# A change to a kernel

A Trainium2 kernel in Tile for eight cores. Each change is traced through the code before it is run; then its result is given, and at the end why.

## The inputs

From the reference program:

~~~python
D_MODEL = 1024
BATCH = 1
SEQ = 4096
DEPTH = 1
CHUNK = 64
N_LEFT_CHUNKS = 8
BAND = (N_LEFT_CHUNKS + 1) * CHUNK
MIX_WIDTH = D_MODEL
ATTN_WIDTH = MIX_WIDTH // 2
HEAD_DIM = 64
N_HEADS = ATTN_WIDTH // HEAD_DIM
REL_CLIP = 256
POOL_WIDTH = MIX_WIDTH - ATTN_WIDTH
POOL_WINDOWS = (2, 4, 8, 16)
N_POOL_GROUPS = len(POOL_WINDOWS)
POOL_GROUP = POOL_WIDTH // N_POOL_GROUPS
IN_WIDTH = 3 * ATTN_WIDTH + POOL_WIDTH + MIX_WIDTH
EPS = 1e-6
NEG_INF = -1e30
kernel_name = "hybrid_chunk_attn_pool_block"
_drawn_inputs = setup_float32
def setup_float32(seed: int = 0) -> dict:
    key = jax.random.key(0)
    ks = jax.random.split(key, 12)
    f32 = jnp.float32
    x = jax.random.normal(ks[0], (BATCH, SEQ, D_MODEL), f32)
    c = jax.random.normal(ks[1], (BATCH, D_MODEL), f32)
    norm_g = 1.0 + 0.02 * jax.random.normal(ks[2], (DEPTH, D_MODEL), f32)
    w_ada = 0.5 * D_MODEL ** -0.5 * jax.random.normal(ks[3], (DEPTH, D_MODEL, 3 * D_MODEL), f32)
    b_ada = 0.02 * jax.random.normal(ks[4], (DEPTH, 3 * D_MODEL), f32)
    w_in = D_MODEL ** -0.5 * jax.random.normal(ks[5], (DEPTH, D_MODEL, IN_WIDTH), f32)
    q_norm_g = 1.0 + 0.02 * jax.random.normal(ks[6], (DEPTH, HEAD_DIM), f32)
    k_norm_g = 1.0 + 0.02 * jax.random.normal(ks[7], (DEPTH, HEAD_DIM), f32)
    rel_bias = 0.5 * jax.random.normal(ks[8], (DEPTH, N_HEADS, 2 * REL_CLIP + 1), f32)
    w_pool = POOL_GROUP ** -0.5 * jax.random.normal(ks[9], (DEPTH, N_POOL_GROUPS, POOL_GROUP, POOL_GROUP), f32)
    pool_scale = 1.0 + 0.02 * jax.random.normal(ks[10], (DEPTH, POOL_WIDTH), f32)
    w_out = MIX_WIDTH ** -0.5 * jax.random.normal(ks[11], (DEPTH, MIX_WIDTH, D_MODEL), f32)
    return {"x": x, "c": c, "norm_g": norm_g, "w_ada": w_ada, "b_ada": b_ada,
            "w_in": w_in, "q_norm_g": q_norm_g, "k_norm_g": k_norm_g,
            "rel_bias": rel_bias, "w_pool": w_pool, "pool_scale": pool_scale,
            "w_out": w_out}
def setup_float32(seed=0):
    import zlib
    import numpy as np
    out = dict(_drawn_inputs(seed))
    spreads = {}
    factors = {'norm_g': 7.117,
     'b_ada': 3.612,
     'q_norm_g': 8.0,
     'k_norm_g': 8.0,
     'rel_bias': 6.399,
     'pool_scale': 8.0}
    for name, (base, spread) in spreads.items():
        noise = np.random.default_rng([zlib.crc32(name.encode()), seed]).standard_normal(out[name].shape)
        drawn = base * np.exp(spread * noise) if base else spread * noise
        out[name] = __import__('jax').numpy.asarray(drawn.astype(out[name].dtype))
    for name, factor in factors.items():
        out[name] = (out[name] * factor).astype(out[name].dtype)
    return out
def setup_inputs():
    return {k: jnp.asarray(v).astype(jnp.bfloat16) for k, v in setup_float32(0).items()}
~~~

## The kernel

This version passes the check below.

~~~python
import ml_dtypes
import numpy as np
import concourse.bass as bass
from concourse import mybir
from concourse.libnrt import (
    PhysicalAddress,
    get_dma_mask_from_physical,
    logical_to_physical_core_id,
)
from concourse.masks import make_identity
BF = mybir.dt.bfloat16
F32 = mybir.dt.float32
ACT = mybir.ActivationFunctionType
ALU = mybir.AluOpType
AX = mybir.AxisListType
POOL = mybir.EngineType.Pool
SP = mybir.EngineType.SP
N_ARMS = 512
WINDOWS = (2, 4, 8, 16)
EPS = 1e-6
MASKED = -1e30
def input_shard_spec():
    every = ("core_a", "core_b", "hbm")
    return {
        "x": (None, every, None),
        "w_ada": (None, None, every),
        "b_ada": (None, every),
    }
def _band_tables():
    s = np.arange(128)[:, None]
    t = np.arange(128)[None, :]
    t16 = np.arange(16)[None, :]
    body = np.zeros((128, 4, 128), np.float32)
    first = np.zeros((128, 4, 128), np.float32)
    prev = np.zeros((128, 4, 16), np.float32)
    for g, w in enumerate(WINDOWS):
        inside = (s <= t) & (s > t - w)
        body[:, g] = inside / w - (s == t)
        first[:, g] = inside / np.minimum(t + 1, w) - (s == t)
        prev[:, g] = ((s - 128) > (t16 - w)) / w
    flat = lambda a: a.reshape(128, -1)
    ordinary = np.concatenate([flat(body), flat(prev), np.zeros((128, 2))], axis=1)
    rank0 = np.concatenate(
        [flat(first), flat(prev) * 0, np.full((128, 2), MASKED)], axis=1
    )
    per_rank = np.stack([rank0] + [ordinary] * 7)
    return per_rank.astype(ml_dtypes.bfloat16), ordinary.astype(ml_dtypes.bfloat16)
def _targets(arm):
    rank = arm.logical % 8
    base = arm.logical - rank
    phys = [
        logical_to_physical_core_id(base + r, arm.node_id_4 & 1, trn_type="TRN2")
        for r in range(8)
    ]
    return rank, phys
def _engines(phys, src, dst):
    return get_dma_mask_from_physical(phys[src], phys[dst])
def kernel(tc, ins, outs):
    nc = tc.nc
    out = outs[0]
    x, w_in, w_out = ins["x"], ins["w_in"], ins["w_out"]
    per_rank_np, ordinary_np = _band_tables()
    per_rank_tab = nc.inline_tensor(per_rank_np, name="band_first")
    ordinary_tab = nc.inline_tensor(ordinary_np, name="band_rest")
    gate_dram = nc.dram_tensor("gate_row", [8, 128], F32)
    ext_dram = nc.dram_tensor("bias_ext", [8, 768], BF)
    recv = {i: nc.dram_tensor(f"recv{i}", [8, 128, 1024], BF) for i in (2, 3)}
    arm_phys = [logical_to_physical_core_id(r, 0, trn_type="TRN2") for r in range(8)]
    into0 = sum(bin(_engines(arm_phys, r, 0)).count("1") for r in range(1, 8))
    from contextlib import ExitStack
    with ExitStack() as es:
        cst = es.enter_context(tc.tile_pool(name="cst", bufs=1))
        big = es.enter_context(tc.tile_pool(name="big", bufs=1))
        wk = es.enter_context(tc.tile_pool(name="wk", bufs=2))
        sm = es.enter_context(tc.tile_pool(name="sm", bufs=4))
        att = es.enter_context(tc.tile_pool(name="att", bufs=3))
        ps = es.enter_context(tc.psum_pool(name="ps", bufs=1))
        def bank(b, shape=(128, 512), dt=F32):
            return ps.tile(list(shape), dt, name=f"bank{b}", offset=2048 * b)
        PV = 5
        fil_banks = [4, 6, 7]
        def filt(keep=False):
            b = fil_banks.pop(0)
            if not keep:
                fil_banks.append(b)
            return bank(b)
        ident = cst.tile([128, 128], BF, name="ident")
        ident_f = cst.tile([24, 24], F32, name="ident_f")
        flip = cst.tile([128, 128], BF, name="flip")
        warm = cst.tile([128, 512], BF, name="warm")
        c_rows = cst.tile([8, 128], BF, name="c_rows")
        g_rows = cst.tile([8, 128], BF, name="g_rows")
        stage = cst.tile([8, 128], BF, name="stage")
        cz = cst.tile([128, 8, 9], BF, name="cz")
        gcol = cst.tile([128, 8], F32, name="gcol")
        flag = cst.tile([128, 1], F32, name="flag")
        cols = cst.tile([128, 8], F32, name="cols")
        wada = cst.tile([128, 8, 384], BF, name="wada", tag="wg")
        bada = cst.tile([3, 128], BF, name="bada")
        modrow = cst.tile([3, 128], F32, name="modrow")
        every = cst.tile([24, 128], F32, name="every")
        eps_t = cst.tile([128, 1], F32, name="eps_t")
        modc = cst.tile([128, 16], F32, name="modc")
        G = cst.tile([128, 8], F32, name="G")
        qg = cst.tile([128, 1], F32, name="qg")
        bandF = cst.tile([128, 578], BF, name="bandF")
        bandR = cst.tile([128, 578], BF, name="bandR")
        ext = cst.tile([8, 768], BF, name="ext")
        rb = cst.tile([8, 513], BF, name="rb")
        wpool = cst.tile([128, 4, 128], BF, name="wpool")
        xt = big.tile([128, 4, 1024], BF, name="xt")
        hT = big.tile([128, 8, 512], BF, name="hT")
        win = big.tile([128, 8, 3072], BF, name="win")
        recv_sb = {i: big.tile([128, 7, 1024], BF, name=f"recv_sb{i}") for i in (0, 1)}
        wout = big.tile([128, 8, 1024], BF, name="wout")
        kvo = big.tile([128, 2, 4, 512], BF, name="kvo")
        kvh = big.tile([128, 2, 4, 512], BF, name="kvh")
        qz = big.tile([128, 4, 2, 512], BF, name="qz")
        szT = big.tile([128, 8, 512], BF, name="szT")
        u = big.tile([128, 4, 512], BF, name="u")
        uh = big.tile([128, 512], BF, name="uh")
        yT = big.tile([128, 8, 512], BF, name="yT")
        bias = big.tile([128, 8, 640], BF, name="bias")
        kTo, vo = kvo[:, 0], kvo[:, 1]
        kTh, vh = kvh[:, 0], kvh[:, 1]
        es.enter_context(tc.manual_schedule())
        nc.scalar.dma_start(out=c_rows[:], in_=ins["c"][0].rearrange("(a p) -> a p", p=128))
        nc.scalar.dma_start(out=bada[:], in_=ins["b_ada"][0].rearrange("(a p) -> a p", p=128))
        nc.scalar.dma_start(out=g_rows[:], in_=ins["norm_g"][0].rearrange("(a p) -> a p", p=128))
        nc.scalar.dma_start(out=rb[:], in_=ins["rel_bias"][0])
        for half in range(2):
            nc.sync.dma_start(out=wada[:, half * 4:half * 4 + 4, :], in_=ins["w_ada"][0, half * 512:half * 512 + 512].rearrange("(k p) c -> p k c", p=128))
        for i in range(4):
            nc.sync.dma_start(out=xt[:, i, :], in_=x[0, i * 128:(i + 1) * 128, :])
        def load_win(c0, k, n, w=512):
            nc.sync.dma_start(
                out=win[:, k:k + n, c0:c0 + w],
                in_=w_in[0, k * 128:(k + n) * 128, c0:c0 + w].rearrange("(k p) c -> p k c", p=128),
            )
        load_win(512, 0, 2)
        nc.vector.memset(warm[:], 0.0)
        nc.vector.memset(eps_t[:], EPS)
        nc.vector.memset(cz[:], 0.0)
        nc.vector.memset(uh[:], 0.0)
        warm_act = sm.tile([128, 1], F32, name="ss")
        nc.scalar.activation(out=warm_act[:], in_=eps_t[:], func=ACT.Sqrt)
        make_identity(nc, ident[:])
        nc.gpsimd.memset(ident_f[:], 0.0)
        make_identity(nc, ident_f[:], nomemset=True)
        shared = [every[:], kvh[:], uh[:]] + [recv[i][:, :, :] for i in (2, 3)] + [recv_sb[i][:] for i in (0, 1)]
        cc = es.enter_context(
            tc.collective(replica_groups=[list(range(8))], shared_outs=shared, sems=10)
        )
        s_mod, s_kv, s_u = cc.sems[0], cc.sems[1], cc.sems[2]
        s_out = cc.sems[3:10]
        nc.gpsimd.memset(flip[:], 0.0)
        nc.gpsimd.affine_select(out=flip[:], in_=flip[:], compare_op=ALU.not_equal, fill=1.0, base=-127, pattern=[[1, 128]], channel_multiplier=1)
        nc.gpsimd.memset(qz[64:128, :, 0, :], 0.0)
        nc.gpsimd.memset(qz[0:64, :, 1, :], 0.0)
        def spin(n):
            w = bank(7)
            for _ in range(n):
                nc.tensor.matmul(w[:], lhsT=warm[:, 0:128], rhs=warm[:], start=True, stop=True)
        spin(6)
        pc = bank(4, (128, 1024), BF)
        nc.tensor.transpose(pc[:, 0:8], c_rows[:], ident[0:8, 0:8])
        for j in range(3):
            nc.vector.tensor_copy(out=cz[:, :, 4 * j], in_=pc[:, 0:8])
        spin(2)
        pm = bank(5)
        for k in range(8):
            for j in range(3):
                nc.tensor.matmul(pm[0:3, 0:128], lhsT=cz[:, k, 3 * j:3 * j + 3], rhs=wada[:, k, j * 128:(j + 1) * 128], start=k == 0 and j == 0, stop=k == 7 and j == 2)
        def rms_stats(i, eng):
            ss = sm.tile([128, 1], F32, name="ss2")
            junk = wk.tile([128, 1024], BF, name="junk", tag="jk")
            if eng == "act":
                nc.scalar.activation(out=junk[:], in_=xt[:, i, :], func=ACT.Square, accum_out=ss[:])
            else:
                nc.vector.tensor_tensor_reduce(out=junk[:], in0=xt[:, i, :], in1=xt[:, i, :], scale=1.0, scalar=0.0, op0=ALU.mult, op1=ALU.add, accum_out=ss[:])
            return ss
        def rms_root(ss):
            sd = sm.tile([128, 1], F32, name="sd")
            nc.scalar.activation(out=sd[:], in_=ss[:], func=ACT.Sqrt, scale=1.0 / 1024, bias=eps_t[:])
            return sd
        def rms_apply(i, sd):
            rs = sm.tile([128, 1], F32, name="rs")
            nc.vector.reciprocal(out=rs[:], in_=sd[:])
            xi = wk.tile([128, 1024], BF, name="xn", tag="xo", bufs=3)
            nc.vector.tensor_scalar(out=xi[:], in0=xt[:, i, :], scalar1=rs[:], scalar2=None, op0=ALU.mult)
            return xi
        xT = [bank(b, (128, 2, 512), BF) for b in range(4)]
        def rms_turn(i, xi):
            for k in range(8):
                nc.tensor.transpose(xT[k // 2][:, k % 2, i * 128:(i + 1) * 128], xi[:, k * 128:(k + 1) * 128], ident[:])
        sd0 = rms_root(rms_stats(0, "act"))
        nc.vector.tensor_tensor(out=modrow[:], in0=pm[0:3, 0:128], in1=bada[:], op=ALU.add)
        nc.vector.memset(win[0:1, 2, 512:513], 0.0)
        inc = cc.remote_dma_broadcast_einops(every[:], modrow[:], remote_sem=s_mod, repeat="R p f -> S (R p) f")
        load_win(512, 2, 2)
        load_win(512, 4, 2)
        load_win(512, 6, 2)
        pg = bank(4, (128, 1024), BF)
        nc.tensor.transpose(pg[:, 0:8], g_rows[:], ident[0:8, 0:8])
        ss1 = rms_stats(1, "dve")
        ss2 = rms_stats(2, "act")
        sd1 = rms_root(ss1)
        sd2 = rms_root(ss2)
        spin(2)
        rms_turn(0, rms_apply(0, sd0))
        rms_turn(1, rms_apply(1, sd1))
        nc.vector.tensor_copy(out=gcol[:], in_=pg[:, 0:8])
        sd3 = rms_root(rms_stats(3, "act"))
        rms_turn(2, rms_apply(2, sd2))
        xi = rms_apply(3, sd3)
        cc.wait_inc(s_mod, inc, acquire=[every[:]])
        pmc = bank(5)
        nc.tensor.transpose(pmc[:, 0:24], every[:], ident_f[:])
        nc.vector.scalar_tensor_tensor(out=G[:], in0=pmc[:, 8:16], scalar=1.0, in1=gcol[:], op0=ALU.add, op1=ALU.mult)
        nc.vector.tensor_copy(out=modc[:], in_=pmc[:, 0:16])
        rms_turn(3, xi)
        for k in range(8):
            src = xT[k // 2][:, k % 2, :]
            if k in (2, 3, 6, 7):
                nc.scalar.activation(out=hT[:, k, :], in_=src, func=ACT.Identity, scale=G[:, k:k + 1], bias=modc[:, k:k + 1])
            else:
                nc.vector.tensor_scalar(out=hT[:, k, :], in0=src, scalar1=G[:, k:k + 1], scalar2=modc[:, k:k + 1], op0=ALU.mult, op1=ALU.add)
        nc.sync.dma_start(out=gate_dram[:, :], in_=every[16:24, :])
        for k in range(0, 8, 4):
            load_win(1024, k, 4)
        nc.sync.dma_start(out=stage[0:4, :], in_=ins["pool_scale"][0].rearrange("(a p) -> a p", p=128))
        for row, name in ((4, "q_norm_g"), (5, "k_norm_g")):
            for half in range(2):
                nc.sync.dma_start(out=stage[row:row + 1, half * 64:(half + 1) * 64], in_=ins[name][:, :])
        nc.gpsimd.tensor_copy(out=ext[:, 0:383], in_=rb[:, 0:1].to_broadcast([8, 383]))
        nc.gpsimd.tensor_copy(out=ext[:, 383:767], in_=rb[:, 0:384])
        nc.gpsimd.memset(ext[:, 767:768], 0.0)
        nc.sync.dma_start(out=ext_dram[:, :], in_=ext[:])
        for k in range(0, 8, 4):
            load_win(0, k, 4)
        pid = nc.sync.partition_id()
        nc.sync.dma_start(out=bandF[:], in_=per_rank_tab[bass.ds(pid, 1), :, :].rearrange("a p c -> (a p) c"))
        nc.sync.dma_start(out=bias[:], in_=bass.AP(ext_dram, 0, [[1, 128], [768, 8], [1, 640]]))
        for k in range(0, 8, 4):
            load_win(1536, k, 4)
        gate_b = cst.tile([128, 1536], F32, name="gate_b", tag="wg")[:, 0:1024]
        nc.sync.dma_start(out=gate_b[:], in_=bass.AP(gate_dram, 0, [[0, 128], [1, 1024]]))
        for k in range(0, 8, 4):
            load_win(2048, k, 4)
        def rows_to_cols(tp, n, reverse, ms=range(4)):
            if not reverse:
                for m in ms:
                    nc.tensor.transpose(tp[:, m * 128:(m + 1) * 128], n[:, m * 128:(m + 1) * 128], ident[:])
                return tp
            for m in ms:
                nc.tensor.matmul(tp[:, m * 128:(m + 1) * 128], lhsT=n[:, m * 128:(m + 1) * 128], rhs=flip[:], start=True, stop=True)
            return tp
        def proj_rows(ps, i, c0, ks=range(8)):
            for k in ks:
                nc.tensor.matmul(ps, lhsT=hT[:, k, i * 128:(i + 1) * 128], rhs=win[:, k, c0:c0 + 512], start=k == 0, stop=k == 7)
        def norm_square(ps):
            sq = wk.tile([128, 512], F32, name="sq", tag="jk")
            nc.scalar.activation(out=sq[:], in_=ps, func=ACT.Square)
            return sq
        def norm_stats(sq):
            ss = sm.tile([128, 8], F32, name="hss")
            nc.vector.tensor_reduce(out=ss[:], in_=sq[:].rearrange("p (h d) -> p h d", d=64), axis=AX.X, op=ALU.add)
            sd = sm.tile([128, 8], F32, name="hsd")
            nc.scalar.activation(out=sd[:], in_=ss[:], func=ACT.Sqrt, scale=1.0 / 64, bias=eps_t[:])
            return sd
        def norm_apply(ps, sd):
            rs = sm.tile([128, 8], F32, name="hrs")
            nc.vector.reciprocal(out=rs[:], in_=sd[:])
            n = wk.tile([128, 512], BF, name="hn")
            nc.vector.tensor_tensor(
                out=n[:].rearrange("p (h d) -> p h d", d=64),
                in0=ps.rearrange("p (h d) -> p h d", d=64),
                in1=rs[:].unsqueeze(2).to_broadcast([128, 8, 64]),
                op=ALU.mult,
            )
            return n
        kp = [bank(4 + i) for i in range(4)]
        for k in range(8):
            for i in range(4):
                nc.tensor.matmul(kp[i][:], lhsT=hT[:, k, i * 128:(i + 1) * 128], rhs=win[:, k, 512:1024], start=k == 0, stop=k == 7)
        def k_out(i, n):
            tp = rows_to_cols(bank(4 + i, (128, 1024), BF), n, False)
            nc.vector.tensor_copy(out=kTo[:, :, i * 128:(i + 1) * 128], in_=tp[:, 0:512].rearrange("p (m t) -> p m t", m=4))
        def do_v(i):
            vp = bank(i)
            proj_rows(vp[:], i, 1024)
            nc.scalar.copy(out=vo[:, i, :], in_=vp[:])
        sd0 = norm_stats(norm_square(kp[0][:]))
        sq1 = norm_square(kp[1][:])
        do_sq2 = lambda: norm_square(kp[2][:])
        sd1 = norm_stats(sq1)
        n0 = norm_apply(kp[0][:], sd0)
        sd2 = norm_stats(do_sq2())
        n1 = norm_apply(kp[1][:], sd1)
        sd3 = norm_stats(norm_square(kp[3][:]))
        do_v(0)
        do_v(1)
        n2 = norm_apply(kp[2][:], sd2)
        k_out(0, n0)
        n3 = norm_apply(kp[3][:], sd3)
        do_v(2)
        k_out(1, n1)
        do_v(3)
        k_out(2, n2)
        k_out(3, n3)
        nc.vector.memset(wout[0:1, 0, 0:1], 0.0)
        def send_next(srcs, dst, sem):
            for arm in tc.SwitchCoreId([POOL], n=N_ARMS):
                rank, phys = _targets(arm)
                to, frm = (rank + 1) % 8, (rank - 1) % 8
                pa = PhysicalAddress.from_phys(phys[to])
                cc.remote_dma_fused([bass.RemoteDMATransfer(
                    dma_engine_mask=_engines(phys, rank, to), srcs=[srcs],
                    dsts=[bass.Dst(dst, rid=arm.pa.rid, pnc=pa.pnc, write_sem=sem.sem)])])
                cc.wait_inc(sem, bin(_engines(phys, frm, rank)).count("1"), acquire=[dst])
        nc.gpsimd.tensor_copy(out=flag[:], in_=bandF[:, 576:577])
        nc.gpsimd.memset(bias[64:128, :, 576:640], MASKED)
        nc.gpsimd.memset(bias[0:64, :, 0:64], MASKED)
        nc.gpsimd.tensor_scalar(out=bias[:, :, 0:128], in0=bias[:, :, 0:128], scalar1=flag[:], scalar2=None, op0=ALU.add)
        nc.gpsimd.tensor_scalar(out=gate_b[:], in0=gate_b[:], scalar1=0.5, scalar2=None, op0=ALU.mult)
        send_next(kvo[:], kvh[:], s_kv)
        nc.sync.dma_start(out=wout[:], in_=w_out[0].rearrange("(k p) c -> p k c", p=128))
        for k in range(0, 8, 4):
            load_win(2560, k, 4)
        nc.sync.dma_start(out=bandR[:], in_=ordinary_tab[:, :])
        nc.sync.dma_start(out=wpool[:], in_=ins["w_pool"][0].rearrange("g i o -> i g o"))
        pcol = bank(3, (128, 1024), BF)
        nc.tensor.transpose(pcol[:, 0:6], stage[0:6, :], ident[0:6, 0:6])
        nc.vector.tensor_copy(out=cols[:, 0:6], in_=pcol[:, 0:6])
        nc.vector.scalar_tensor_tensor(out=qg[:], in0=cols[:, 4:5], scalar=0.125, in1=cols[:, 5:6], op0=ALU.mult, op1=ALU.mult)
        def q_out(i, n):
            tp = rows_to_cols(bank(7 - i), n, True)
            for hh in range(2):
                ps64 = slice(hh * 64, (hh + 1) * 64)
                dst = qz[ps64, :, hh, i * 128:(i + 1) * 128]
                src = tp[ps64, 0:512].rearrange("p (m t) -> p m t", m=4)
                if hh == 0:
                    nc.vector.tensor_scalar(out=dst, in0=src, scalar1=qg[ps64, :], scalar2=None, op0=ALU.mult)
                else:
                    nc.scalar.activation(out=dst, in_=src, func=ACT.Copy, scale=qg[ps64, :])
        qp = {i: bank(7 - i) for i in (3, 2, 1, 0)}
        qs = lambda i: norm_stats(norm_square(qp[i][:]))
        proj_rows(qp[3][:], 3, 0)
        sd3 = qs(3)
        proj_rows(qp[2][:], 2, 0)
        n3 = norm_apply(qp[3][:], sd3)
        sd2 = qs(2)
        q_out(3, n3)
        proj_rows(qp[1][:], 1, 0)
        n2 = norm_apply(qp[2][:], sd2)
        sd1 = qs(1)
        q_out(2, n2)
        proj_rows(qp[0][:], 0, 0)
        n1 = norm_apply(qp[1][:], sd1)
        sd0 = qs(0)
        order = [(i, h) for i in (3, 2, 1, 0) for h in range(8)]
        negm, rsum, pvs, pts, ps_ = {}, {}, {}, {}, {}
        def scores(n):
            i, h = order[n]
            m, hh = divmod(h, 2)
            sps = bank(2 * (n % 2), (128, 1024))
            tok = slice(i * 128, (i + 1) * 128)
            if h == 0:
                negm[i] = sm.tile([128, 8], F32, name="negm")
                rsum[i] = sm.tile([128, 8], F32, name="rsum")
            nh = (4 - i) * 128
            nc.tensor.matmul(sps[:, 512 - nh:512], lhsT=qz[:, m, hh, tok], rhs=kTh[:, m, i * 128:512], start=True, stop=True)
            nc.tensor.matmul(sps[:, 512:512 + (i + 1) * 128], lhsT=qz[:, m, hh, tok], rhs=kTo[:, m, 0:(i + 1) * 128], start=True, stop=True)
            sp = att.tile([128, 640], F32, name="sp", bufs=2)
            nc.vector.tensor_tensor_reduce(
                out=sp[:], in0=sps[:, i * 128:i * 128 + 640], in1=bias[:, h, :], scale=-1.0, scalar=3.0e38,
                op0=ALU.add, op1=ALU.min, accum_out=negm[i][:, h:h + 1])
            if i > 0:
                t = 4 - i
                blk = bias[:, h, t * 128:(t + 1) * 128]
                nc.gpsimd.tensor_scalar(out=blk, in0=blk, scalar1=flag[:], scalar2=None, op0=ALU.add)
            p = att.tile([128, 640], BF, name="p")
            nc.scalar.activation(out=p[:], in_=sp[:], func=ACT.Exp, scale=-1.0, bias=negm[i][:, h:h + 1], accum_out=rsum[i][:, h:h + 1])
            ps_[n] = p
        def turn(n):
            p = ps_.pop(n)
            tp = bank(2 * (n % 2), (128, 1024), BF)
            for t in range(5):
                nc.tensor.transpose(tp[:, t * 128:(t + 1) * 128], p[:, t * 128:(t + 1) * 128], ident[:])
            pt = att.tile([128, 640], BF, name="pt", bufs=2)
            nc.vector.tensor_copy(out=pt[:], in_=tp[:, 0:640])
            pts[n] = pt
        def values(n):
            i, h = order[n]
            if h == 0:
                pvs[i] = bank(PV)
            pt = pts.pop(n)
            for t in range(5):
                w = i + t
                v = vh[:, w, h * 64:(h + 1) * 64] if w < 4 else vo[:, w - 4, h * 64:(h + 1) * 64]
                nc.tensor.matmul(pvs[i][:, h * 64:(h + 1) * 64], lhsT=pt[:, t * 128:(t + 1) * 128], rhs=v, start=t == 0, stop=t == 4)
        a_tiles = {}
        def normalise(i, h0, h1):
            if h0 == 0:
                a_tiles[i] = wk.tile([128, 512], BF, name="a")
            rinv = sm.tile([128, 8], F32, name="rinv")
            nc.vector.reciprocal(out=rinv[:, h0:h1], in_=rsum[i][:, h0:h1])
            nc.vector.tensor_tensor(
                out=a_tiles[i][:, h0 * 64:h1 * 64].rearrange("p (h d) -> p h d", d=64),
                in0=pvs[i][:, h0 * 64:h1 * 64].rearrange("p (h d) -> p h d", d=64),
                in1=rinv[:, h0:h1].unsqueeze(2).to_broadcast([128, h1 - h0, 64]), op=ALU.mult)
        def gated(i, m0, m1):
            tok = slice(i * 128, (i + 1) * 128)
            tp = rows_to_cols(filt(), a_tiles[i], True, range(m0, m1))
            nc.vector.tensor_tensor(
                out=yT[:, m0:m1, tok], in0=tp[:, m0 * 128:m1 * 128].rearrange("p (m t) -> p m t", t=128),
                in1=szT[:, m0:m1, tok], op=ALU.mult)
        later = []
        def flush():
            while later:
                later.pop(0)()
        def fill_u(i):
            ps_u = filt()
            for k in range(0, 8, 2):
                proj_rows(ps_u[:], i, 1536, range(k, k + 2))
                if k == 6:
                    nc.scalar.copy(out=u[:, i, :], in_=ps_u[:])
                yield 2
        def fill_z(g):
            zp = filt()
            c0 = 2048 + g * 128
            for k in range(8):
                nc.tensor.matmul(zp[:], lhsT=win[:, k, c0:c0 + 128], rhs=hT[:, k, :], start=k == 0, stop=k == 7)
                if k == 7:
                    t = wk.tile([128, 512], F32, name="t", tag="jk")
                    nc.scalar.activation(out=t[:], in_=zp[:], func=ACT.Tanh, scale=0.5)
                    later.append(lambda: nc.vector.scalar_tensor_tensor(out=szT[:, g, :], in0=t[:], scalar=1.0, in1=zp[:], op0=ALU.add, op1=ALU.mult))
                if k % 2:
                    yield 2
        mixes = {}
        def fill_mix(g):
            mp = filt()
            ch = slice(g * 128, (g + 1) * 128)
            for i in (3, 2, 1, 0):
                band = bandF if i == 0 else bandR
                before = uh[:, ch] if i == 0 else u[:, i - 1, ch]
                nc.tensor.matmul(mp[:, i * 128:(i + 1) * 128], lhsT=u[:, i, ch], rhs=band[:, g * 128:(g + 1) * 128], start=True, stop=False)
                nc.tensor.matmul(mp[:, i * 128:i * 128 + 16], lhsT=before, rhs=band[:, 512 + g * 16:512 + (g + 1) * 16], start=False, stop=True)
            mixes[g] = wk.tile([128, 512], BF, name="mix")
            nc.scalar.copy(out=mixes[g][:], in_=mp[:])
            yield 1.2
        def fill_pool(g):
            flush()
            yp = filt()
            nc.tensor.matmul(yp[:], lhsT=wpool[:, g, :], rhs=mixes[g][:], start=True, stop=True)
            nc.vector.scalar_tensor_tensor(out=yT[:, 4 + g, :], in0=yp[:], scalar=cols[:, g:g + 1], in1=szT[:, 4 + g, :], op0=ALU.mult, op1=ALU.mult)
            yield 1
        def deliver(i, o, cs, sem):
            tok = slice(i * 128, (i + 1) * 128)
            for arm in tc.SwitchCoreId([POOL, SP], n=N_ARMS):
                rank, phys = _targets(arm)
                if rank == 0:
                    nc.gpsimd.dma_start(out=out[0, tok, cs], in_=o[:, cs])
                    landed = recv[i][1:8, :, cs] if i in recv else recv_sb[i][:, :, cs]
                    cc.wait_inc(sem, into0, acquire=[landed])
                    dst = out[0].rearrange("(r j p) d -> j r p d", r=8, j=4)[i, 1:8, :, cs]
                    if i not in recv:
                        dst = dst.rearrange("r p d -> p r d")
                    nc.sync.dma_start(out=dst, in_=landed)
                else:
                    pa = PhysicalAddress.from_phys(phys[0])
                    there = recv[i][rank][:, cs] if i in recv else recv_sb[i][:, rank - 1, cs]
                    cc.remote_dma(there, o[:, cs], remote_sem=sem, pid=pa.pnc, routing_id=arm.pa.rid, dma_engine_mask=_engines(phys, rank, 0))
        def out_mm(po, i, half, ms, first, last):
            tok = slice(i * 128, (i + 1) * 128)
            for m in ms:
                nc.tensor.matmul(po[:], lhsT=yT[:, m, tok], rhs=wout[:, m, half * 512:(half + 1) * 512], start=first and m == ms[0], stop=last and m == ms[-1])
        def fill_out(i):
            o = wk.tile([128, 1024], BF, name="o", tag="xo", bufs=3)
            for half in range(2):
                cs = slice(half * 512, (half + 1) * 512)
                po = filt()
                out_mm(po, i, half, (4, 5), True, False)
                yield 2
                out_mm(po, i, half, (6, 7), False, False)
                yield 2
                out_mm(po, i, half, (0, 1), False, False)
                yield 2
                out_mm(po, i, half, (2, 3), False, True)
                def fin(po=po, cs=cs, half=half):
                    nc.vector.tensor_tensor(out=o[:, cs], in0=po[:], in1=xt[:, i, cs], op=ALU.add)
                    if half == 1:
                        deliver(i, o, slice(0, 1024), s_out[i])
                later.append(fin)
                yield 2
        last_po = []
        def fill_last():
            for half in range(2):
                last_po.append(filt(keep=True))
                out_mm(last_po[half], 0, half, (4, 5, 6, 7), True, False)
                yield 4
        def chain(*gens):
            for g in gens:
                yield from g
        pace = {3: 5.0, 2: 5.0, 1: 5.0, 0: 3.2}
        fillers = chain(
            fill_u(1), fill_u(0), *[fill_z(g) for g in range(5)], fill_mix(0),
            fill_z(5), fill_pool(0), fill_mix(1), fill_z(6), fill_pool(1), fill_mix(2),
            fill_z(7), fill_pool(2), fill_mix(3), fill_pool(3), fill_out(3), fill_out(2), fill_out(1), fill_last())
        scores(0)
        scores(1)
        u3 = bank(4)
        proj_rows(u3[:], 3, 1536)
        nc.scalar.copy(out=u[:, 3, :], in_=u3[:])
        send_next(u[112:128, 3, :], uh[112:128, :], s_u)
        q_out(1, n1)
        n0 = norm_apply(qp[0][:], sd0)
        for _ in fill_u(2):
            pass
        q_out(0, n0)
        wout_jobs = [(m, half) for m in range(8) for half in range(2)]
        spent, budget = 0.0, 0.0
        for n, (i, h) in enumerate(order):
            turn(n)
            if n > 0:
                values(n - 1)
            if n > 0 and h == 0:
                normalise(i + 1, 0, 8)
            flush()
            if h == (4 if i == 2 else 1) and i < 3:
                gated(i + 1, 0, 4)
            if n < 16:
                m, half = wout_jobs[n]
                w = wout[:, m, half * 512:(half + 1) * 512]
                nc.gpsimd.tensor_tensor(out=w, in0=w, in1=gate_b[:, half * 512:(half + 1) * 512], op=ALU.mult)
            if i == 0 and h == 5:
                normalise(0, 0, 4)
            if i == 0 and h == 6:
                gated(0, 0, 2)
            budget += pace[i]
            placed = n + 2 >= 32
            while spent < budget:
                if not placed and spent >= budget - pace[i] + 3.9:
                    scores(n + 2)
                    placed = True
                spent += next(fillers, 99)
            if not placed:
                scores(n + 2)
        for _ in fillers:
            pass
        flush()
        values(31)
        for half in range(2):
            out_mm(last_po[half], 0, half, (0, 1), False, False)
        normalise(0, 4, 8)
        gated(0, 2, 4)
        o = wk.tile([128, 1024], BF, name="o", tag="xo", bufs=3)
        for half in range(2):
            out_mm(last_po[half], 0, half, (2, 3), False, True)
            for b in range(2):
                cs = slice(half * 512 + b * 256, half * 512 + (b + 1) * 256)
                nc.vector.tensor_tensor(out=o[:, cs], in0=last_po[half][:, b * 256:(b + 1) * 256], in1=xt[:, 0, cs], op=ALU.add)
                deliver(0, o, cs, s_out[(0, 4, 5, 6)[2 * half + b]])
~~~

## The check

Each version is built for the chip and then run in the instruction-level simulator with its race detector on. The run must end, and the outputs must be finite and agree with the reference within bounds. A version can fail by a data race, a semaphore race, a deadlock, NaN or inf, wrong values, a read of memory that it has not written, or a refusal by the build. The simulator fills memory that was never written with NaN and refuses most reads of bytes that still belong to an earlier tile. Tile gives a tile its slot at its first write; tiles of one tag take their slots in the order in which the code first writes them, while other ready work may be reordered; a deadlock over slots is found when the kernel is built.

## Change 1, to the kernel above

~~~diff
--- before.py
+++ after.py
@@ -79,10 +79,19 @@
             return ps.tile(list(shape), dt, name=f"bank{b}", offset=2048 * b)
         PV = 5
         fil_banks = [4, 6, 7]
-        def filt(keep=False):
-            b = fil_banks.pop(0)
+        later, pending, holder = [], set(), [0]
+        def flush():
+            pending.clear()
+            while later:
+                later.pop(0)()
+        def filt(only=(4, 6, 7), keep=False):
+            b = next(b for b in fil_banks if b in only)
+            fil_banks.remove(b)
             if not keep:
                 fil_banks.append(b)
+            if b in pending:
+                flush()
+            holder[0] = b
             return bank(b)
         ident = cst.tile([128, 128], BF, name="ident")
         ident_f = cst.tile([24, 24], F32, name="ident_f")
@@ -350,12 +359,14 @@
         proj_rows(qp[2][:], 2, 0)
         n3 = norm_apply(qp[3][:], sd3)
         sd2 = qs(2)
+        proj_rows(qp[1][:], 1, 0, range(4))
         q_out(3, n3)
-        proj_rows(qp[1][:], 1, 0)
+        proj_rows(qp[1][:], 1, 0, range(4, 8))
         n2 = norm_apply(qp[2][:], sd2)
         sd1 = qs(1)
+        proj_rows(qp[0][:], 0, 0, range(4))
         q_out(2, n2)
-        proj_rows(qp[0][:], 0, 0)
+        proj_rows(qp[0][:], 0, 0, range(4, 8))
         n1 = norm_apply(qp[1][:], sd1)
         sd0 = qs(0)
         order = [(i, h) for i in (3, 2, 1, 0) for h in range(8)]
@@ -415,10 +426,6 @@
             nc.vector.tensor_tensor(
                 out=yT[:, m0:m1, tok], in0=tp[:, m0 * 128:m1 * 128].rearrange("p (m t) -> p m t", t=128),
                 in1=szT[:, m0:m1, tok], op=ALU.mult)
-        later = []
-        def flush():
-            while later:
-                later.pop(0)()
         def fill_u(i):
             ps_u = filt()
             for k in range(0, 8, 2):
@@ -426,20 +433,22 @@
                 if k == 6:
                     nc.scalar.copy(out=u[:, i, :], in_=ps_u[:])
                 yield 2
-        def fill_z(g):
-            zp = filt()
+        def fill_z(g, only=(4, 6, 7)):
+            zp = filt(only)
+            mine = holder[0]
             c0 = 2048 + g * 128
             for k in range(8):
                 nc.tensor.matmul(zp[:], lhsT=win[:, k, c0:c0 + 128], rhs=hT[:, k, :], start=k == 0, stop=k == 7)
                 if k == 7:
                     t = wk.tile([128, 512], F32, name="t", tag="jk")
                     nc.scalar.activation(out=t[:], in_=zp[:], func=ACT.Tanh, scale=0.5)
+                    pending.add(mine)
                     later.append(lambda: nc.vector.scalar_tensor_tensor(out=szT[:, g, :], in0=t[:], scalar=1.0, in1=zp[:], op0=ALU.add, op1=ALU.mult))
                 if k % 2:
                     yield 2
         mixes = {}
         def fill_mix(g):
-            mp = filt()
+            mp = filt((4,))
             ch = slice(g * 128, (g + 1) * 128)
             for i in (3, 2, 1, 0):
                 band = bandF if i == 0 else bandR
@@ -451,7 +460,7 @@
             yield 1.2
         def fill_pool(g):
             flush()
-            yp = filt()
+            yp = filt((4,))
             nc.tensor.matmul(yp[:], lhsT=wpool[:, g, :], rhs=mixes[g][:], start=True, stop=True)
             nc.vector.scalar_tensor_tensor(out=yT[:, 4 + g, :], in0=yp[:], scalar=cols[:, g:g + 1], in1=szT[:, 4 + g, :], op0=ALU.mult, op1=ALU.mult)
             yield 1
@@ -477,22 +486,20 @@
                 nc.tensor.matmul(po[:], lhsT=yT[:, m, tok], rhs=wout[:, m, half * 512:(half + 1) * 512], start=first and m == ms[0], stop=last and m == ms[-1])
         def fill_out(i):
             o = wk.tile([128, 1024], BF, name="o", tag="xo", bufs=3)
-            for half in range(2):
-                cs = slice(half * 512, (half + 1) * 512)
-                po = filt()
-                out_mm(po, i, half, (4, 5), True, False)
-                yield 2
-                out_mm(po, i, half, (6, 7), False, False)
-                yield 2
-                out_mm(po, i, half, (0, 1), False, False)
-                yield 2
-                out_mm(po, i, half, (2, 3), False, True)
-                def fin(po=po, cs=cs, half=half):
-                    nc.vector.tensor_tensor(out=o[:, cs], in0=po[:], in1=xt[:, i, cs], op=ALU.add)
-                    if half == 1:
-                        deliver(i, o, slice(0, 1024), s_out[i])
-                later.append(fin)
-                yield 2
+            po = [filt(), filt()]
+            for ms in ((4, 5), (6, 7), (0, 1), (2, 3)):
+                if ms == (0, 1):
+                    flush()
+                for half in range(2):
+                    cs = slice(half * 512, (half + 1) * 512)
+                    out_mm(po[half], i, half, ms, ms[0] == 4, ms[0] == 2)
+                    if ms[0] == 2:
+                        t = wk.tile([128, 512], F32, name="t", tag="jk")
+                        nc.scalar.copy(out=t[:], in_=po[half][:])
+                        nc.gpsimd.tensor_tensor(out=o[:, cs], in0=t[:], in1=xt[:, i, cs], op=ALU.add)
+                        if half == 1:
+                            deliver(i, o, slice(0, 1024), s_out[i])
+                    yield 2
         last_po = []
         def fill_last():
             for half in range(2):
@@ -502,21 +509,31 @@
         def chain(*gens):
             for g in gens:
                 yield from g
+        def weave(big, *small):
+            for n, cost in enumerate(big):
+                yield cost
+                if n % 2 == 0 and n // 2 < len(small):
+                    yield from small[n // 2]
         pace = {3: 5.0, 2: 5.0, 1: 5.0, 0: 3.2}
+        zb = (6, 7)
         fillers = chain(
-            fill_u(1), fill_u(0), *[fill_z(g) for g in range(5)], fill_mix(0),
-            fill_z(5), fill_pool(0), fill_mix(1), fill_z(6), fill_pool(1), fill_mix(2),
-            fill_z(7), fill_pool(2), fill_mix(3), fill_pool(3), fill_out(3), fill_out(2), fill_out(1), fill_last())
+            fill_u(1), fill_u(0), *[fill_z(g) for g in range(4)],
+            weave(fill_z(4, zb), fill_mix(0)),
+            weave(fill_z(5, zb), fill_pool(0), fill_mix(1)),
+            weave(fill_z(6, zb), fill_pool(1), fill_mix(2)),
+            weave(fill_z(7, zb), fill_pool(2), fill_mix(3)),
+            fill_pool(3), fill_out(3), fill_out(2), fill_out(1), fill_last())
         scores(0)
         scores(1)
         u3 = bank(4)
         proj_rows(u3[:], 3, 1536)
-        nc.scalar.copy(out=u[:, 3, :], in_=u3[:])
+        nc.vector.tensor_copy(out=u[:, 3, :], in_=u3[:])
         send_next(u[112:128, 3, :], uh[112:128, :], s_u)
         q_out(1, n1)
         n0 = norm_apply(qp[0][:], sd0)
-        for _ in fill_u(2):
-            pass
+        u2 = bank(5)
+        proj_rows(u2[:], 2, 1536)
+        nc.scalar.copy(out=u[:, 2, :], in_=u2[:])
         q_out(0, n0)
         wout_jobs = [(m, half) for m in range(8) for half in range(2)]
         spent, budget = 0.0, 0.0
~~~

### Trace

1. The hunks, in order.
   - `filt` gains `only`, `pending` and `holder`; `later` and `flush` move up. Banks 4, 6, 7.
   - Q projections for i=1 and i=0 are split into k 0..3 and k 4..7 around `q_out(3)` and `q_out(2)`. Banks 6, 7 and 4, 5.
   - `fill_z` takes `only`, records its bank and adds it to `pending`. Tag `jk`.
   - `fill_mix` and `fill_pool` are pinned to bank 4.
   - `fill_out` holds two banks, drains by ScalarE into `t` (tag `jk`, bufs 2), adds on GpSimd into `o` (tag `xo`), and delivers inline.
   - `weave` interleaves small generators inside `fill_z`.
   - The u3 copy moves to VectorE; u2 uses bank 5 explicitly.

2. Q split. `qp = {i: bank(7 - i)}` gives qp3 bank 4, qp2 bank 5, qp1 bank 6, qp0 bank 7. `q_out(3, n3)` takes `bank(7 - 3)` = 4. Does a start in bank 4 clear an open group in bank 6? The Trainium skill's PSUM page says `first_mm` clears only the 2 KiB bank holding the output. The open group of qp1 is in 6, so its bits stay. `q_out(2)` uses bank 5 while qp0 is open in 7. In `proj_rows` the flags are `start=k == 0, stop=k == 7`, right across the split. Tiles of different banks have different tags. This closes.

3. Are qp tiles allocated before use in the order of first writes? qp1 is first written before q_out(3)'s bank 4 tile; these are separate tags. The bank 4 tile needs qp3 released: its last reader is `n3 = norm_apply(...)`, emitted before `q_out(3)`. Bank 5: `n2` precedes `q_out(2)`. Bank 6: `q_out(1, n1)` comes after `n1`. Bank 7: `n0` precedes `q_out(0)`.

4. u3 and u2. `u3 = bank(4)` follows q_out(3)'s tile, whose readers are emitted already. `nc.vector.tensor_copy(out=u[:, 3, :], in_=u3[:])` reads PSUM and writes bf16 SBUF, legal. `send_next(u[112:128, 3, :]...)` follows it; Tile tracks the read. `u2 = bank(5)` follows q_out(2)'s bank 5 tile, whose readers precede. PV is bank 5: `pvs[3] = bank(PV)` is first written in `values(0)`, after u2's ScalarE copy in code. Previously fill_u(2) used filt, rotating the list: first call took 4, leaving [6,7,4]. Now the list starts [4,6,7] at the loop.
   Next filt is fill_u(1) on bank 4: the prior tile there is u3, read by VectorE already. fill_u(0) takes 6 (prior q_out(1) tile), then fill_z(0) takes 7 (q_out(0) tile). All prior readers are emitted. No race.

5. Walk of filt. List after u1, u0: [7,4,6]. z0:7, z1:4, z2:6, z3:7, with `gated(3)` inserting filt calls elsewhere. `gated(i+1)` runs at i=2,h=4; i=1,h=1; i=0,h=1. When a bank is rotated to one with a pending `later` closure reading zp, `flush()` runs before `bank(b)`, so the VectorE read is emitted before the next write of the slot. z closures hold the zp tile, and reuse needs two other banks first; even with `only=(6,7)` pending covers it.

6. Can filt hand out a bank whose group is still open? Weave: z4 takes from (6,7), yields after k=1; then `small[0]` runs at n=0, mix0 on bank 4, complete within its first step (its copy is emitted before yield). Then z4 goes on. If `gated` interrupts between yields: z holds say 6; its filt takes the first of the list. The list after z4 takes 6 has 6 at the end; after mix takes 4, 4 goes to the end: [7,6,4]. gated takes 7, list [6,4,7]. Another filt before z4 ends: pool or mix are pinned to 4, so 6 is not taken. A second gated in the same z4 would be needed, and gated calls are at least five pairs apart (from n=12 to n=17 to n=25). A z of 8 units plus small steps spans about two heads. Closed. Is z5 next on (6,7) with list [6,4,7]? z5 takes 6, pending has 6 after z4's k=7, so flush runs first. Closed.

7. Unwoven z and u: z0 with 7 held, at most one gated between. Budget: 5 per head. At n=12 spent is about 65 units: u 16, z0..z3 32 (48), z4+mix 9.2 (57.2), z5+pool+mix 10.2 (67.4). So gated(3) falls around z5's weave. gated(3,0,4) needs szT[:, 0:4], written by closures of z0..z3, flushed at each head. fine.

8. Weave semantics in z5: big yields n=0..3, small at n=0 (fill_pool(0)) and n=2 (fill_mix(1)). `fill_pool(0)` flushes; it reads `szT[:, 4]`, from z4's closure, in `later` or already run. Then `mixes[0]` exists. `yp = filt((4,))`: mix0's tile is read by its ScalarE copy. Its writes are matmul then VectorE read of yp; the next mix1 on 4 follows. In z7: pool2 at n=0 reads szT 6, from z6's closure, flushed. `fill_pool(3)` follows z7 and flushes first. Closed.

9. Late-binding: `later.append(lambda: ... szT[:, g, :], t, zp)`. Those are locals of that generator, which never changes them. `holder[0]` is read at once as `mine`. Good.

10. Tag `jk`, bufs 2: `t` in fill_z, read by a later closure. Between t's write and its flush, can two more `jk` tiles be written? In weave z→ the next z's t is 8 units off, with flush each head and in pool. z4's t then z5's t: pool(0) flushes. z0..z3: each head flushes, 5 units per head, so a closure waits at most one head; a loop can run a few units over, but two later z ends need 16 units. Closed. In fill_out: t for half 0, yield, t for half 1; the GpSimd reads are emitted inline. A z7 closure was flushed by fill_pool(3). mix tag `mix` bufs 2: mixes[g] is read by pool g before mix g+2. Good.

11. fill_out banks. `po = [filt(), filt()]` holds two of three banks for 16 units; gated uses filt between. Suppose the list is [a,b,c] at the start: after, [c,a,b]. A gated call takes c, leaving [a,b,c]. A second gated before this fill_out ends would take a. And fill_out(3), then fill_out(2), take at their start a and b (if one gated happened, done). Total units: 48 + 9.2 + 10.2*3 + 1 = 88.8 at pool(3) end; fill_out(3) runs to about 104.8, fill_out(2) to 120.8, fill_out(1) to 136.8, last to 144.8. Budget at head n through n=23 is 5(n+1): 104.8 near n=20, 120.8 at n≈24, after 23 3.2 each: n=24 gives 123.2, 136.8 near n=29. gated(2) at n=17: spent about 85 to 89, before or at pool(3). gated(1) at n=25: inside fill_out(1), one gated. gated(0,0,2) at n=30: budget 120+3.2*6=139.2 at n=29, so fill_out(1) has ended at n=29 or just then; spent lies at ≥139.2, in fill_last. Budget at the start of n=30 is 139.2, so spent ≥139.2: fill_last has run its first yield (140.8).

12. Does fill_out(1) read yT tokens for i=1 after gated(1)? `ms == (0, 1)` for i=1 occurs after 8 units, at 128.8+. gated(1) is emitted at n=25's start, with spent ≥123.2 and below 123.2+2, i.e. 124.8. Before. fill_out(2) reads (0,1) at about 112.8, after gated(2) at n=17. fill_out(3) likewise. Good.

13. fill_last with keep: `filt(keep=True)` removes a bank. At 136.8 the list after fill_out(1)'s pair and gated(1) is [a,b,c]; last takes a, then at n=30 gated(0,0,2) takes b, list [c,b], fill_last's second takes c, list [b]. The final gated(0,2,4) uses b. It holds neither last_po bank. `next(b for ...)` never runs empty.

14. GpSimd add: `in0=t[:]` fp32 SBUF, `in1=xt` bf16 SBUF, out `o` bf16. None in PSUM, legal. ScalarE evacuates po, legal. `deliver` then reads o by GpSimd DMA or remote DMA; both halves are written by GpSimd in program order, but the tracked dependency orders the DMA. o is `xo` bufs 3: xi tiles done; three fill_outs and the last make four, the last o reuses fill_out(3)'s slot or a later one, as before the change. `o` is first written at its half 0, in code order.

15. Does the manual schedule leave queue-order cycles? The Pool queue holds `send_next`, wout scaling, bias adds and now the output adds. Rank 0's deliver waits on Pool and SP for `s_out[i]` in its switch; others' sends depend on their own Pool adds, preceded by no wait on rank 0 beyond its earlier sends and signals. In rank 0, if `cc.wait_inc` sits on Pool ahead of a later `bias` flag add or output add, rank 0 delays only; others do not wait for rank 0's later work. Last wait: bias flag adds come from scores through n=29 and are read by scores i−1; Pool stalls at deliver(3) until all peers send, and peers need nothing more from rank 0 by then than its sends and signals emitted earlier, the kv and u sends among them. No cycle.

16. wout scaling is done in n<16 (Pool), while fill_out reads start at n≈17. Written before read in code order.

17. Forecast: the riskiest new access is the reuse of a fill bank with a delayed z read, closed by `if b in pending: flush()` ahead of `return bank(b)`; the held pair in `fill_out` meets at most one `gated` call each by the unit count. A pass is expected, with leftover doubt over the paced counts.

Verdict before the run: it passes the check (chance of passing: 80 in 100).

### Result

The version passed the check.

## Why change 1 passed

A near version deadlocked:

~~~text
concourse.bass_interp.DeadlockException: Deadlock detected!
Tile bank7_3119 (needed by I-3120, InstMatmult from kernel.py::436) is waiting for a slot of tag 'offset=14336 bytes=2048 bufs=1 align_bytes=32' of pool 'ps' (bufs=1); all of that tag's slots are held by bank7_3043.
If the tiles on a line above must be live at the same time, raise bufs= for their tag or give some of them another tag.
If tiles on the same bytes must be live at the same time, give one of them other bytes, for example with offset= or a larger ring window.
Core 0, ins I-3121, InstMatmult from kernel.py::436 deadlocked waiting for instruction I-3120, InstMatmult from kernel.py::436 to start in instruction I-3121
[cut]
~~~

From that version to this one:

~~~diff
--- before.py
+++ after.py
@@ -80,4 +80,9 @@
         PV = 5
         fil_banks = [4, 6, 7]
+        later, pending, holder = [], set(), [0]
+        def flush():
+            pending.clear()
+            while later:
+                later.pop(0)()
         def filt(only=(4, 6, 7), keep=False):
             b = next(b for b in fil_banks if b in only)
@@ -85,4 +90,7 @@
             if not keep:
                 fil_banks.append(b)
+            if b in pending:
+                flush()
+            holder[0] = b
             return bank(b)
         ident = cst.tile([128, 128], BF, name="ident")
@@ -419,8 +427,4 @@
                 out=yT[:, m0:m1, tok], in0=tp[:, m0 * 128:m1 * 128].rearrange("p (m t) -> p m t", t=128),
                 in1=szT[:, m0:m1, tok], op=ALU.mult)
-        later = []
-        def flush():
-            while later:
-                later.pop(0)()
         def fill_u(i):
             ps_u = filt()
@@ -432,4 +436,5 @@
         def fill_z(g, only=(4, 6, 7)):
             zp = filt(only)
+            mine = holder[0]
             c0 = 2048 + g * 128
             for k in range(8):
@@ -438,4 +443,5 @@
                     t = wk.tile([128, 512], F32, name="t", tag="jk")
                     nc.scalar.activation(out=t[:], in_=zp[:], func=ACT.Tanh, scale=0.5)
+                    pending.add(mine)
                     later.append(lambda: nc.vector.scalar_tensor_tensor(out=szT[:, g, :], in0=t[:], scalar=1.0, in1=zp[:], op0=ALU.add, op1=ALU.mult))
                 if k % 2:
~~~

The easiest place to break is the reuse of a bank by `fill_z` while the previous `fill_z` still has its VectorE read queued in `later`.

Counting units from the list [4, 6, 7]: `fill_u(1)` and `fill_u(0)` take 4 and 6, z0 to z3 take 7, 4, 6, 7, z4 takes 6, mix 0 takes 4, and z5 takes 7. At n=12 `spent` is 60.2, inside z5 and after `fill_pool(0)` took 4; `gated(3, 0, 4)` then takes 6. Mix 1 takes 4, leaving [7, 6, 4]. So z6, restricted to (6, 7), takes 7, the bank z5 has just finished, and z5's closure was appended at its k=7 in the same iteration (n=13), after that iteration's `flush()`.

`if b in pending:` / `flush()` emits that read before z6's first matmul. Tile frees a tile's slot only after every access to that tile; the message shows bank 7's only slot (`bufs=1`) still held.

The near version lacks this. Its matmul waits for bank 7, "held by bank7_3043", z5's tile by the count above, and under this kernel's manual schedule the release lies behind it: `fill_pool(1)` would flush only after z6's first yield, and `scores(15)`, emitted in between, puts TensorE matmuls behind z6's and a VectorE read of them ahead of the flushed read.

On a chip. No chip run of this version is shown, and a pass in the simulator leaves that open.

The trace in hindsight. The forecast was right. Step 5 decided it: `flush()` runs before `bank(b)`. Step 6's example is not the one that occurs: "z5 takes 6, pending has 6" needs a `gated` inside z4, but at n=12 `spent` is 60.2, so z5 had already taken bank 7 and z6 meets 7 again. Step 7's "At n=12 spent is about 65 units" is off for the same reason: 65 is the budget set later in that iteration, after `gated` has run. Its conclusion, that `gated(3)` falls in z5's weave, is true.

Step 15 is false in "Pool stalls at deliver(3) until all peers send": `cc.wait_inc` executes nothing by default; rank 0's later accesses of `landed` wait, here the `nc.sync.dma_start`. For the same reason "Rank 0's deliver waits on Pool and SP" is wrong about Pool: only the DMA on SP waits. Also false there is "bias flag adds come from scores through n=29": `if i > 0:` ends them with `scores(23)`, which is emitted at n=21. Its conclusion of no cycle stands without the stall.

The pass settles the leftover doubt over the paced counts.

To carry over. When work that reads a PSUM tile is queued in Python for later emission, and the choice of banks is narrowed, run the rotation by hand, interrupting calls included, and check that the queued read is emitted before the next write to that bank.
